# A change to a kernel

A Trainium2 kernel in raw Bass. Each change is traced through the code before it is run; then its result is given, and at the end why.

## The inputs

From the reference program:

~~~python
D_MODEL = 1024
BATCH = 1
SEQ = 256
DEPTH = 2
DEC_BATCH = 8
DEC_SEQ = 1
PAST_LEN = 2048
PAGE_SIZE = 128
N_MIX = 4
N_HEADS = 4
HEAD_DIM = 64
MIX_WIDTH = N_HEADS * HEAD_DIM
RWKV_W_RANK = 64
RWKV_A_RANK = 64
RWKV_G_RANK = 128
RWKV_COLS = 3 * MIX_WIDTH + RWKV_W_RANK + RWKV_A_RANK + RWKV_G_RANK
HGRN_COLS = 4 * MIX_WIDTH
RET_COLS = 4 * MIX_WIDTH
MLSTM_QK = 2 * MIX_WIDTH
MLSTM_COLS = 4 * MIX_WIDTH + 2 * N_HEADS
GATE_COLS = N_MIX * D_MODEL
IN_COLS = RWKV_COLS + HGRN_COLS + RET_COLS + MLSTM_COLS + GATE_COLS
MLSTM_CONV = 4
CHUNK = 64
RET_THETA = 10000.0
PEER_HEADS = 8
PEER_N_KEYS = 128
PEER_N_EXPERTS = PEER_N_KEYS * PEER_N_KEYS
PEER_TOPK = 16
PEER_QDIM = 128
PEER_QHALF = PEER_QDIM // 2
PEER_BLOCK = 256
NORM_EPS = 1e-6
RWKV_GN_EPS = 64e-5
HEAD_NORM_EPS = 1e-5
MASK_NEG = -1e30
LB_FLOOR = 1e-30
kernel_name = 'hybrid_rwkv7_hgrn2_retnet_mlstm_peer_step'
~~~

The reference program's inputs, by name, type and shape:

~~~text
x_prompt: float32 [1, 256, 1024]
x_sample: float32 [8, 1, 1024]
state_rwkv_shift: float32 [2, 8, 1024]
state_rwkv_S: float32 [2, 8, 4, 64, 64]
state_hgrn_S: float32 [2, 8, 4, 64, 64]
state_ret_S: float32 [2, 8, 4, 64, 64]
state_mlstm_conv: float32 [2, 8, 3, 512]
state_mlstm_C: float32 [2, 8, 4, 64, 64]
state_mlstm_n: float32 [2, 8, 4, 64]
state_mlstm_m: float32 [2, 8, 4]
ln1_g: float32 [2, 1024]
w_in: float32 [2, 1024, 8200]
rwkv_mu: float32 [2, 1024]
rwkv_w0: float32 [2, 256]
rwkv_w_up: float32 [2, 64, 256]
rwkv_a0: float32 [2, 256]
rwkv_a_up: float32 [2, 64, 256]
rwkv_g_up: float32 [2, 128, 256]
rwkv_k_k: float32 [2, 256]
rwkv_k_a: float32 [2, 256]
rwkv_r_k: float32 [2, 256]
rwkv_ln_g: float32 [2, 256]
rwkv_ln_b: float32 [2, 256]
hgrn_lb_logits: float32 [2, 256]
hgrn_norm_g: float32 [2, 256]
mlstm_conv_w: float32 [2, 4, 512]
mlstm_conv_b: float32 [2, 512]
mlstm_ig_b: float32 [2, 4]
mlstm_fg_b: float32 [2, 4]
mlstm_norm_g: float32 [2, 256]
w_branch: float32 [2, 4, 256, 1024]
w_out: float32 [2, 1024, 1024]
ln2_g: float32 [2, 1024]
peer_w_q: float32 [2, 1024, 1024]
peer_keys: float32 [2, 8, 2, 128, 64]
peer_u: float32 [2, 16384, 1024]
peer_v: float32 [2, 16384, 1024]
lnf_g: float32 [1024]
~~~

## The kernel

This version passes the check below. Parts that the changes do not touch are left out, as marked.

~~~python
from contextlib import ExitStack
import numpy as np
import concourse.bass as bass
from concourse import mybir
F32 = mybir.dt.float32
U32 = mybir.dt.uint32
ALU = mybir.AluOpType
ACT = mybir.ActivationFunctionType
AX_X = mybir.AxisListType.X
P = 128
D = 1024
KT = D // P
SEQ = 256
NS = 8
N = SEQ + NS
L = 2
H = 4
HD = 64
PR = H // 2
TT = SEQ // P
CH = 64
NCH = SEQ // CH
# ... lines 23 to 27 left out
BLOCK = 2048
N_IN, N_MIXED = 32, 16
N_BLOCKS = N_IN + 4 + 4 + 4
SUB = 16
NSUB = SEQ // SUB
# ... lines 33 to 44 stand in the diff
BIG = 3.0e38
PE_STEPS = ("ket", "vt", "dl", "hy", "lr", "kk", "rk", "tr", "bv", "rot", "if", "rows", "svt", "sa", "po", "mean", "xt")
NORM_EPS, RWKV_EPS, HEAD_EPS = 1e-6, 64e-5, 1e-5
HG, RW, RT, ML = 0, 8, 16, 24
# ... lines 49 to 53 left out
V_F, V_K, V_Q, V_V, V_RW = 0, 3, 6, 9, 12
RW_W, RW_K, RW_R, RW_KK, RW_KKA, RW_V = range(12, 18)
NVEC = 18
NGLA = 12
def constants():
# ... lines 59 to 108 left out
    for pr in range(PR):
# ... lines 110 to 113 left out
    t["eps"] = np.tile([NORM_EPS, RWKV_EPS, HEAD_EPS, 1.0], (P, 1))
    at, n = {}, 0
    for k, v in t.items():
        at[k] = (n, v.shape[1])
        n += v.shape[1]
    return np.concatenate([np.asarray(v, np.float32) for v in t.values()], 1).astype(np.float32), at, n
_, CONST_AT, NCONST = constants()
ARENA = 22352
def build(nc, A, O):
    with ExitStack() as ctx:
# ... lines 124 to 126 left out
        def sem(name, per_layer=True):
            s = ctx.enter_context(nc.semaphore(name))
            if per_layer:
                sems[name] = s
            return s
        x = sb("x", [P, KT, N])
        const = sb("const", [P, NCONST])
# ... lines 134 to 140 left out
        st = sb("st", [P, 4, 16, HD])
        st_n = sb("st_n", [P, 16])
# ... lines 143 to 145 left out
        xn = sb("xn", [P, KT, N])
        ring = sb("ring", [P, 5, BLOCK])
        layer_off = sb("layer_off", [P, 1])
        keyz = sb("keyz", [P, 2, 2, PR, SEQ])
        vpad = sb("vpad", [P, 2, H, 3 * HD])
        upad = sb("upad", [P, H, 3 * HD])
# ... lines 152 to 156 left out
        ps = ctx.enter_context(nc.psum_tensor("ps", [P, 8, 512], F32))
# ... lines 158 to 163 left out
        def carve(*shape, at=None, dt=F32):
            n = int(np.prod(shape))
            if at is None:
                at = top[0]
                top[0] += n
            assert at + n <= ARENA, (at, n)
            v = arena[:, at:at + n]
            if dt != F32:
                v = v.bitcast(dt)
            if len(shape) == 1:
                return v
            names = " ".join(f"d{i}" for i in range(len(shape)))
            return v.rearrange(f"p ({names}) -> p {names}", **{f"d{i}": s for i, s in enumerate(shape)})
        proj = carve(32, N)
        yy = carve(8, N)
# ... lines 179 to 187 left out
        chunk_m = carve(8, 512, at=mix)
# ... lines 189 to 193 left out
        kr = carve(PR, TT, 256)
# ... lines 195 to 227 left out
        gv = carve(NVEC, 16)
        gvv = carve(4, HD)
        big1, big2 = carve(3, 16, HD), carve(16, HD)
        nq = carve(16)
# ... lines 232 to 243 stand in the diff
        eidx = carve(TT, SLOTS)
        gate_w = carve(TT, SLOTS)
# ... lines 246 to 275 left out
        def row(k):
            return low_rows[:, k, :] if k < 4 else ring[:, k - 4, :]
# ... lines 278 to 295 stand in the diff
        row_free = [sem(f"row_free{j}", False) for j in range(SLOT)]
        arrive = sem("arrive", False)
        go = {e: sem(f"go_{e}", False) for e in ("pe", "act", "dve", "pool")}
        def step(name):
            steps = PE_STEPS if name.startswith("pe_") else ACT_STEPS
            return steps.index(name.split("_")[1]) + 1
        def take(e, s, n):
            e.wait_ge(s, n)
            e.sem_clear(s)
        class Own:
            def __init__(self, e, name):
                self.e, self.s, self.n = e, sem(name, False), 0
# ... lines 308 to 320 left out
        def bc(ap, k, shape):
            return ap.unsqueeze(k).to_broadcast(shape)
        @block.sync
        def _(e):
# ... lines 325 to 327 left out
            with e.Fori(0, L) as l:
                def lay(name):
                    return A[name][bass.ds(l, 1)]
                for dst, name in ((par[:, :], "par"), (wa_up[:, :], "wa_up"), (g_up[:, :], "g_up")):
                    e.dma_start(dst, lay(name).rearrange("a p c -> p (a c)")).then_inc(S("sp_par"), 16)
                e.dma_start(w_if[:, :, :].rearrange("p a b -> p (a b)"), lay("w_if").rearrange("a p c -> p (a c)")).then_inc(S("sp_par"), 16)
                for dst, name in ((st[:, :, :, :].rearrange("p a b c -> p (a b c)"), "st"), (st_n[:, :], "st_n"),
                                  (st_shift[:, :, :].rearrange("p a b -> p (a b)"), "st_shift"),
                                  (st_conv[:, :, :, :].rearrange("p a b c -> p (a b c)"), "st_conv"), (m_old[:, :], "m_old")):
                    e.dma_start(dst, lay(name).rearrange("a p c -> p (a c)")).then_inc(S("sp_par"), 16)
                def block_of(j, n):
                    take(e, w_free[j], 1)
                    e.dma_start(ring[:, j, :], A["w"][bass.ds(n, 1)].rearrange("a p c -> p (a c)")).then_inc(w_full[j], 16)
                for n in range(20):
# ... lines 342 to 348 stand in the diff
                e.dma_start(O["scratch"][0:NGLA * NS, :], svt[0:NGLA * NS, :, :].rearrange("p a b -> p (a b)")).then_inc(S("sp_svw"), 16)
                e.dma_start(O["scratch"][NGLA * NS:NVEC * NS, :], svt2[0:(NVEC - NGLA) * NS, :, :].rearrange("p a b -> p (a b)")).then_inc(S("sp_svw"), 16)
                e.wait_ge(S("sp_svw"), 32)
                e.dma_start(gv[:, :, :], O["scratch"].rearrange("(v b) (q k) -> (b q) v k", v=NVEC, k=16)).then_inc(S("sp_svr"), 16)
                for n, v in enumerate((V_V, V_V + 1, V_V + 2, RW_V)):
                    src = O["scratch"][v * NS:(v + 1) * NS, :].rearrange("b (h c) -> (b h) c", c=HD)
                    e.dma_start(gvv[:, n, :], bc(src, 1, [32, 4, HD])).then_inc(S("sp_svr"), 16)
                e.wait_ge(S("dve_shift"), 1)
                e.dma_start(O["shift"][bass.ds(l, 1)].rearrange("a p c -> p (a c)"), out_shift[:, :, :].rearrange("p a b -> p (a b)")).then_inc(S("sp_out"), 16)
# ... lines 358 to 369 stand in the diff
                                  ("st", st[:, :, :, :].rearrange("p a b c -> p (a b c)")), ("st_n", st_n[:, :])):
                    e.dma_start(O[name][bass.ds(l, 1)].rearrange("a p c -> p (a c)"), src).then_inc(S("sp_out"), 16)
                e.wait_ge(S("dve_x"), KT)
                e.dma_start(keys[:, :, :].rearrange("p a b -> p (a b)"), lay("keys").rearrange("a p c -> p (a c)")).then_inc(S("sp_keys"), 16)
                e.wait_ge(S("dve_route"), 2)
# ... lines 375 to 387 left out
                for s in go.values():
                    e.sem_inc(s, 1)
            e.wait_ge(S("dve_xn"), 1)
            e.dma_start(O["y"], xn[:, :, :]).then_inc(S("sp_out"), 16)
            e.wait_ge(S("sp_out"), 16)
        @block.tensor
        def _(e):
            mm = e.matmul
            def bank(b, n=N, lo=0):
                return ps[:, b, lo:lo + n]
            def sum_squares(sq_, k):
                e.wait_ge(S("dve_sq"), k)
                for kt in range(KT):
# ... lines 401 to 407 stand in the diff
                e.wait_ge(S("dve_xn"), 1)
                def column_tile(t):
# ... lines 410 to 413 left out
                    for kt in range(KT):
                        at = b * D + kt * P
                        m = mm(bank(b), ring[:, j, at:at + P], xn[:, kt, :], start=kt == 0, stop=kt == KT - 1)
                    m.then_inc(bank_full[b], 1)
                nothing = C("zero", P)
                by_sub = ps[:, 6, :].rearrange("p (a c w) -> p a c w", a=PR, w=SUB)
                def head_sum(j):
                    e.wait_ge(S("dve_hp"), j + 1)
# ... lines 422 to 428 left out
                for t in range(32):
# ... lines 430 to 457 left out
                    if t == 25:
                        for c in range(1, NSUB):
                            e.wait_ge(S("dve_hs"), c)
                            for h in range(H):
                                pr, q = divmod(h, 2)
                                ch = slice(HD * q, HD * q + HD)
                                m = mm(ps[ch, 6, pr * SEQ + c * SUB:pr * SEQ + c * SUB + SUB], hst[ch, pr, c - 1, :],
# ... lines 465 to 481 stand in the diff
                    mm(bank(2 + pr), wa_up[0:HD, c], proj[0:HD, RW + 6, :], start=True, stop=True)
                    mm(bank(4 + pr), wa_up[HD:P, c], proj[HD:P, RW + 6, :], start=True, stop=True)
                    m = mm(bank(6 + pr), g_up[:, c], proj[:, RW + 7, :], start=True, stop=True)
                m.then_inc(S("pe_step"), 1)
                e.wait_ge(S("dve_kk2"), 1)
# ... lines 487 to 501 stand in the diff
                        for pr in range(PR):
                            m = e.transpose(ps[:, 4 + n, tt * 256 + pr * P:tt * 256 + pr * P + P], src[:, pr, tt * P:tt * P + P], C("ident"))
                m.then_inc(S("pe_step"), 1)
                e.wait_ge(S("pool_kz"), 1)
# ... lines 506 to 516 left out
                for n in range(TT * H):
# ... lines 518 to 523 stand in the diff
                        for h in range(H):
# ... lines 525 to 527 left out
                    for tt in range(TT):
                        e.wait_ge(S("dve_r"), 2 * k + tt + 1)
# ... lines 530 to 532 left out
                        for h in range(H):
                            n = tt * H + h
                            m = mm(bank((7, 0)[tt], P, h * P), rr[:, tt, h, :], xt[:, n, :], start=True, stop=True)
                        m.then_inc(S("pe_p"), 1)
                for c in range(NCH):
                    tt, cp = c // 2, HD * (c % 2)
# ... lines 539 to 569 stand in the diff
                        for tt in range(TT):
# ... lines 571 to 576 stand in the diff
                        b = 6 + h % 2
# ... lines 578 to 583 left out
                    def over_keys(out, late, values):
                        for q, tt in ((0, 0), (0, 1), (1, 1), (1, 0)):
                            h = 2 * pr + q
                            pad = HD - HD * q
# ... lines 588 to 604 left out
                    if mixer:
                        for pr in range(PR):
                            for tt in range(TT):
                                m = mm(bank(6, 1, 256 + pr), ktok[:, tt, pr * P:pr * P + P], C("ones", 1), start=tt == 0, stop=tt == TT - 1)
                    m.then_inc(S("pe_cf"), 1)
                e.wait_ge(S("act_y"), NCH)
                e.wait_ge(S("dve_sbd"), NCH + 1)
# ... lines 612 to 625 stand in the diff
                for h in range(H):
                    mm(bank(h // 2, SEQ, SEQ * (h % 2)), const[0:4, a + h * P:a + h * P + P], rows[0:4, 5, 0:SEQ], start=True, stop=True)
                a = CONST_AT["pairsel"][0]
                for pr in range(PR):
                    mm(bank(2 + pr, 280), const[0:4, a + pr * P:a + pr * P + P], rowx[0:4, 0:280], start=True, stop=True)
# ... lines 631 to 638 stand in the diff
                    e.transpose(ps[0:NGLA * NS, 5, pr * P:pr * P + P], sv[:, pr, 0:NGLA, :].rearrange("p a b -> p (a b)"), C("ident"))
# ... lines 640 to 645 stand in the diff
                e.wait_ge(S("dve_po"), 1)
# ... lines 647 to 665 left out
                for o in range(KT):
# ... lines 667 to 669 left out
                    for m_, b in enumerate(BRANCH_BANKS):
                        take(e, bank_free[b], 1)
                        for k in range(2):
                            at = (o % 2) * D + (2 * m_ + k) * P
# ... lines 674 to 676 left out
                def project(src, tag, done):
                    for o in range(KT):
# ... lines 679 to 683 left out
                        for kt in range(KT):
                            at = (o % 2) * D + kt * P
# ... lines 686 to 691 left out
                for o in range(KT + 1):
                    if o < KT:
# ... lines 694 to 697 left out
                        for kt in range(KT):
                            at = (o % 2) * D + kt * P
# ... lines 700 to 710 left out
                for tt in range(3):
                    for g in range(2):
                        b = 2 + 2 * tt + g
                        for k in range(4):
                            kt = 4 * g + k
# ... lines 716 to 762 left out
        def _(e):
            own = Own(e, "act_own")
            act = e.activation
            def bank(b, n=N, lo=0, p0=0, p1=P):
                return ps[p0:p1, b, lo:lo + n]
            def eps(i):
                a = CONST_AT["eps"][0]
                return const[:, a + i:a + i + 1]
# ... lines 771 to 777 left out
            with e.Fori(0, L) as l:
# ... lines 779 to 793 left out
                for t in range(8, 32):
# ... lines 795 to 813 left out
                    if t == 26:
                        e.wait_ge(S("pe_step"), step("pe_hy"))
                        act(yy[:, 2:4, 0:SEQ], bank(6, 512).rearrange("p (a b) -> p a b", b=SEQ), ACT.Copy).then_inc(S("act_step"), 1)
                        e.wait_ge(S("dve_hs"), NSUB)
# ... lines 818 to 820 left out
                e.sem_inc(S("act_step"), 1)
                e.wait_ge(S("sp_par"), 16 * 9)
# ... lines 823 to 831 stand in the diff
                            e.sem_inc(w_free[g // 2 % 4], 1)
                e.wait_ge(S("dve_xs"), 1)
                act(proj[0:HD, RW + 6, :], proj[0:HD, RW + 6, :], ACT.Tanh)
                act(proj[:, RW + 7, :], proj[:, RW + 7, :], ACT.Sigmoid).then_inc(S("act_step"), 1)
                e.wait_ge(S("pe_step"), step("pe_lr"))
                for pr in range(PR):
                    act(loga[:, pr, :], bank(2 + pr), ACT.Sigmoid, bias=V("w0", pr))
                    act(aa[:, pr, :], bank(4 + pr), ACT.Sigmoid, bias=V("a0", pr)).then_inc(S("act_wa"), 1)
                for pr in range(PR):
                    act(gg[:, pr, :], bank(6 + pr), ACT.Copy).then_inc(S("act_wag"), 1)
                e.wait_ge(S("act_wag"), 2)
                for b in (6, 7):
                    e.sem_inc(bank_free[b], 1)
                e.wait_ge(S("pe_step"), step("pe_kk"))
# ... lines 846 to 858 stand in the diff
                    src = bank(4, 256, 256 * tt)
                    act(vpad[:, tt, :, HD:2 * HD], src.rearrange("p (h c) -> p h c", c=HD), ACT.Copy)
# ... lines 861 to 863 left out
                    i = act(kbt[:, tt, :], bank(6, 256, 256 * tt), ACT.Copy)
                i.then_inc(S("act_step"), 1)
# ... lines 866 to 873 stand in the diff
                        act(vpad[:, tt, :, HD:2 * HD], bank(4, 256, 256 * tt).rearrange("p (h c) -> p h c", c=HD), ACT.Copy)
                    act(ktok[:, :, :].rearrange("p a b -> p (a b)"), bank(5, 512), ACT.Copy).then_inc(S("act_cv"), 1)
# ... lines 876 to 884 left out
                    act(sfin[:, :, :].rearrange("p a b -> p (a b)"), bank(6, 256), ACT.Copy).then_inc(S("act_co"), 1)
                    e.wait_ge(S("act_co"), mixer + 1)
# ... lines 887 to 892 stand in the diff
                act(rows[0:4, 1, :], ps[0:4, 3, 0:N], ACT.Identity, bias=V("fg_b")[0:4, :]).then_inc(S("act_step"), 1)
                e.wait_ge(S("dve_r1"), 1)
                own(act(rows[0:4, 3, :], rows[0:4, 2, :], ACT.Exp, scale=-1.0))
# ... lines 896 to 902 stand in the diff
                    act(dst[:, 0:SEQ], src[:, 0:SEQ], ACT.Silu, bias=V("cb", t))
                    act(dst[:, SEQ:N], src[:, SEQ:288].rearrange("p (b j) -> p b j", j=4)[:, :, 3], ACT.Silu, bias=V("cb", t)).then_inc(S("act_silu"), 1)
                act(out_conv[:, :, 0, :], cpad[:, :, SEQ:SEQ + 3], ACT.Copy)
# ... lines 906 to 912 stand in the diff
                    i = act(fa[:, pr, :], bank(2 + pr, 2 * NS, N), ACT.Exp)
# ... lines 914 to 920 stand in the diff
                act(sv[:, :, V_V + 2, :], proj[:, ML + 4:ML + 6, SEQ:N], ACT.Copy).then_inc(S("act_step"), 1)
                e.wait_ge(S("pe_step"), step("pe_svt"))
                act(svt[0:NGLA * NS, :, :].rearrange("p a b -> p (a b)"), bank(5, 256, p1=NGLA * NS), ACT.Copy)
                act(svt2[0:(NVEC - NGLA) * NS, :, :].rearrange("p a b -> p (a b)"), bank(6, 256, p1=(NVEC - NGLA) * NS), ACT.Copy).then_inc(S("act_step"), 1)
# ... lines 925 to 931 stand in the diff
                gate_tiles(sum(GATES_AT[:3]))
                e.wait_ge(S("dve_yc"), 1)
                act(rs8[:, :, :], yy[:, :, :], ACT.Square).then_inc(S("act_step"), 1)
                gate_tiles(GATES_AT[3])
                for t in range(8):
                    e.wait_ge(S("pe_var"), t + 1)
                    act(fg8[:, t, :], bank(VAR_BANKS[t]), ACT.Sqrt, bias=eps(1 if t < 2 else 2)).then_inc(S("act_var"), 1)
                e.wait_ge(S("act_var"), 8)
                for b in BRANCH_BANKS:
                    e.sem_inc(bank_free[b], 1)
                gate_tiles(32 - EARLY_GATES - sum(GATES_AT))
                root(2, rstd)
                e.wait_ge(S("dve_qz"), 1)
                for o in range(KT + 1):
                    if o < KT:
                        e.wait_ge(S("pe_wq"), o + 1)
                        act(qpe[:, o, :], bank(6 + o % 2, SEQ), ACT.Copy).then_inc(S("act_q"), 1)
                        own_cols = qz[:, o, :].rearrange("p (b h) -> p b h", h=PH)[:, :, o]
                        act(own_cols, bank(6 + o % 2, NS, SEQ), ACT.Copy).then_inc(S("act_q"), 1)
                        if o % 2:
                            e.sem_inc(w_free[o // 2], 1)
                    if o and o % 2 == 0:
                        b = o // 2 - 1
                        e.wait_ge(S("pe_ps"), o)
                        act(sc0[:, 4 * b:4 * b + 4, :].rearrange("p a b -> p (a b)"), bank(b, 512), ACT.Copy).then_inc(S("act_ps"), 1)
# ... lines 957 to 1003 left out
        def _(e):
# ... lines 1005 to 1015 left out
            with e.Fori(0, L) as l:
# ... lines 1017 to 1024 left out
                for j in range(1, SUB):
                    before = sub(HG) if j == 1 else pairs[j - 1]
                    if j > 1:
                        e.wait_ge(S("pool_hg"), j - 1)
                    tt_(pairs[j], before[:, :, :, 1:], sub(HG + 2)[:, :, :, 1:SUB + 1 - j], ALU.mult).then_inc(S("pool_hg"), 1)
# ... lines 1030 to 1032 left out
                by_head(1, kb).then_inc(S("pool_kz"), 1)
                e.wait_ge(S("dve_qk"), 1)
                e.wait_ge(S("pe_cm"), 8)
# ... lines 1036 to 1068 stand in the diff
                    own(e.tensor_copy(ix[:, par, :], src))
                def fetch(par):
# ... lines 1071 to 1074 left out
                for tt in range(TT):
                    e.wait_ge(S("dve_route"), 3 if tt else 1)
# ... lines 1077 to 1087 left out
        def _(e):
            own = Own(e, "dve_own")
            tt_, ts, stt = e.tensor_tensor, e.tensor_scalar, e.scalar_tensor_tensor
            def bank(b, n=N, lo=0, p0=0, p1=P):
                return ps[p0:p1, b, lo:lo + n]
# ... lines 1093 to 1114 left out
            with e.Fori(0, L) as l:
# ... lines 1116 to 1168 left out
                e.tensor_copy(out_shift[:, :, :], raw[:, :, SEQ - 1:N]).then_inc(S("dve_shift"), 1)
# ... lines 1170 to 1194 left out
                e.sem_inc(S("dve_rk"), 1)
# ... lines 1196 to 1237 left out
                e.sem_inc(S("dve_sbd"), 1)
                e.wait_ge(S("act_step"), step("act_bv"))
                for c in range(NCH):
# ... lines 1241 to 1248 left out
                    for pr in range(PR):
                        at = c * CH + CH - 1
                        i = stt(sbd2[:, (c + 1) % 2, pr, :], sb1[:, pr, :], e_b[:, pr, at:at + 1], C("headsum"), ALU.mult, ALU.mult)
                    i.then_inc(S("dve_sbd"), 1)
                e.wait_ge(S("dve_sbd"), NCH + 1)
                e.wait_ge(S("act_y"), NCH)
                e.wait_ge(S("pe_step"), step("pe_rot"))
                for t in range(4):
                    sc_ = 1.0 if t < 2 else HD ** -0.5
                    dst = (qr, kq)[t // 2][:, t % 2, :]
                    stt(u1[:, 0, :], proj[:, RT + t, :], sc_, C("cos"), ALU.mult, ALU.mult)
# ... lines 1260 to 1265 left out
                e.sem_inc(S("dve_qk"), 1)
# ... lines 1267 to 1282 left out
                e.sem_inc(S("dve_r1"), 1)
# ... lines 1284 to 1311 left out
                e.sem_inc(S("dve_rows"), 1)
# ... lines 1313 to 1324 left out
                e.sem_inc(S("dve_dt"), 1)
                e.sem_inc(S("dve_qk"), 1)
                e.wait_ge(S("act_step"), step("act_dt"))
                own(tt_(att, att, bc(C("causal"), 1, [P, H, ATT]), ALU.mult))
                e.tensor_copy(small[:, 16:20], att[:, :, SEQ - 1])
# ... lines 1330 to 1344 stand in the diff
                for q in range(2):
                    p0, p1 = HD * q, HD * q + HD
# ... lines 1347 to 1355 left out
                e.sem_inc(S("dve_yy"), 1)
                e.wait_ge(S("pe_step"), step("pe_mean"))
                for t in (0, 1, 6, 7):
                    i = tt_(yy[:, t, :], yy[:, t, :], bank(t), ALU.subtract)
                own(i)
                e.sem_inc(S("dve_yc"), 1)
                e.wait_ge(S("act_var"), 8)
                e.wait_ge(S("act_step"), step("act_og"))
                own(e.reciprocal(fg8, fg8))
                own(tt_(yy, yy, fg8, ALU.mult))
                for pr in range(PR):
                    i = ts(yy[:, pr, :], yy[:, pr, :], V("ln_g", pr), V("ln_b", pr), ALU.mult, ALU.add)
                    stt(yy[:, 2 + pr, :], yy[:, 2 + pr, :], V("hg", pr), proj[:, HG + 6 + pr, :], ALU.mult, ALU.mult)
                    stt(yy[:, 6 + pr, :], yy[:, 6 + pr, :], V("mg", pr), proj[:, ML + 6 + pr, :], ALU.mult, ALU.mult)
# ... lines 1370 to 1373 left out
                e.sem_inc(S("dve_yn"), 1)
# ... lines 1375 to 1402 left out
                e.sem_inc(S("dve_qz"), 1)
# ... lines 1404 to 1459 left out
                        e.sem_inc(S("dve_route"), 1)
# ... lines 1461 to 1510 left out
OUTS = dict(y=[P, KT * N], shift=[L, P, 8 * (NS + 1)], conv=[L, P, 4 * (NS + 1) * 3], m=[L, 4, NS + 1], st=[L, P, 4 * 16 * HD],
            st_n=[L, P, 16], p_rw=[L, P, 2 * P], p_ret=[L, P, 2 * P], p_ml=[L, P, 2 * P], p_n=[L, P, PR], p_hg=[L, P, PR * HD])
def kernel(**inputs):
# ... lines 1514 to 1560 left out
    feed = dict(
# ... lines 1562 to 1565 left out
        st=per_layer(state),
        st_n=a["state_mlstm_n"].reshape(L, P, 16),
# ... lines 1568 to 1588 left out
    st = o["st"].reshape(L, NS, H, 4, 4, 16, HD).transpose(0, 4, 1, 2, 3, 5, 6).reshape(L, 4, NS, H, HD, HD)
# ... lines 1590 to 1599 left out
~~~

## The check

Each version is built for the chip and then run in the instruction-level simulator with its race detector on. The run must end, and the outputs must be finite and agree with the reference within bounds. A version can fail by a data race, a semaphore race, a deadlock, NaN or inf, wrong values, a read of memory that it has not written, or a refusal by the build. The simulator fills memory that was never written with NaN and refuses most reads of bytes that still belong to an earlier tile.

## Change 1, to the kernel above

~~~diff
--- before.py
+++ after.py
@@ -33,12 +33,13 @@
 SLOT = 8
 PAIRS_AFTER = {9: (0,), 10: (1,), 11: (2,), 12: (3,), 13: (4, 5), 14: (6, 7), 15: (8, 9), 16: (10, 11), 17: (12, 13), 18: (14, 15)}
 ADD_LAG = 3
-EARLY_GATES = 8
+EARLY_GATES = 14
 RWKV_GATES = 4
-GATES_AT = (3, 10, 2, 1)
+CHAIN_GATES = 3
+GATES_AT = (2, 7, 2, 1)
 VAR_BANKS = (0, 1, 4, 5, 6, 7, 0, 1)
 BRANCH_BANKS = (0, 1, 4, 5)
-BRANCH_SLOTS = (4, 0, 1, 2)
+BRANCH_SLOTS = (0, 1, 2, 3)
 STRETCHES = (1, 3, 4, 5, 7, 8, 9, 11, 12, 13, 14, 16)
 EXP_AT = (4, 13)
 ATT = SEQ + P
@@ -232,12 +233,13 @@
         po = carve(4, 2, HD)
         pn = carve(1)
         sa, sab = carve(HD), carve(HD)
-        more_gates = carve(6, N)
         rs8 = carve(8, N, at=mix)
         fg8 = carve(8, N, at=mix + 8 * N)
         merged = carve(8, N, at=mix)
-        used_up = [t for t in range(32) if t not in (HG + 6, HG + 7, RT + 6, RT + 7, ML + 6, ML + 7)]
-        gates = [proj[:, t, :] for t in used_up] + [more_gates[:, t, :] for t in range(32 - len(used_up))]
+        side = ring[:, 4, 0:7 * N].rearrange("p (a b) -> p a b", b=N)
+        used_up = [t for t in range(RW, 32) if t not in (RT + 6, RT + 7, ML + 6, ML + 7)]
+        gates = [proj[:, HG + t, :] for t in range(6)] + [side[:, t, :] for t in range(7)]
+        gates += [proj[:, t, :] for t in used_up[:32 - len(gates)]]
         rstd = yy[:, 0, :]
         top[0] = 0
         xtok = carve(3, D)
@@ -278,18 +280,18 @@
         for name in (
                 "act_co act_cv act_ps act_q act_rt act_silu act_step act_top act_var act_wa act_wag act_y "
                 "dve_att dve_cm dve_cum dve_cv dve_dt dve_hg dve_inv dve_kk2 dve_kr dve_kw dve_mg dve_pm "
-                "dve_hb dve_hk dve_hp dve_ht dve_hs dve_po dve_qk dve_qz dve_r dve_r1 dve_rk dve_route dve_rows dve_sa dve_sbd dve_shift dve_sq dve_sv "
+                "dve_hb dve_hk dve_hp dve_ht dve_hs dve_po dve_qk dve_qz dve_r dve_r1 dve_rk dve_route dve_rows dve_sa dve_sbd dve_shift dve_sq dve_st dve_sv "
                 "dve_top dve_u dve_x dve_xn dve_xs dve_yc dve_yn dve_yy "
                 "pe_cf pe_cm pe_co pe_ctr pe_hh pe_hi pe_ks pe_p pe_ps pe_s pe_sc pe_ss pe_y pe_step pe_t pe_u pe_var pe_wo "
                 "pe_wq dve_hid act_dg pe_acc pe_xa act_acc "
-                "pool_gla pool_hg pool_kz pool_rw pool_sa pool_st "
+                "pool_hg pool_kz "
                 "sp_dfin sp_hfin sp_keys sp_out sp_par sp_rw sp_sr sp_svr sp_svw sp_sw ").split():
             sem(name)
         once = {name: sem(name, False) for name in ("sp_once", "pool_zero", "dve_lb", "act_lb")}
         def S(name):
             return once[name] if name in once else sems[name]
-        w_full = [sem(f"w_full{j}", False) for j in range(5)]
-        w_free = [sem(f"w_free{j}", False) for j in range(5)]
+        w_full = [sem(f"w_full{j}", False) for j in range(4)]
+        w_free = [sem(f"w_free{j}", False) for j in range(4)]
         bank_full = [sem(f"bank_full{j}", False) for j in range(8)]
         bank_free = [sem(f"bank_free{j}", False) for j in range(8)]
         row_full = [sem(f"row_full{j}", False) for j in range(SLOT)]
@@ -342,7 +344,6 @@
                     block_of(n % 4, l * N_BLOCKS + n)
                 e.wait_ge(S("dve_sbd"), NCH + 1)
                 e.dma_start(O["p_rw"][bass.ds(l, 1)].rearrange("a p c -> p (a c)"), sbd[:, :, :].rearrange("p a b -> p (a b)")).then_inc(S("sp_rw"), 16)
-                block_of(4, l * N_BLOCKS + N_IN)
                 for j in range(4):
                     block_of(j, l * N_BLOCKS + N_MIXED + 4 + j)
                 e.wait_ge(S("act_step"), step("act_svt"))
@@ -358,12 +359,12 @@
                 with e.Fori(2, 4) as i:
                     for j in range(4):
                         block_of(j, l * N_BLOCKS + N_MIXED + i * 4 + j)
-                for j in range(3):
-                    block_of(j, l * N_BLOCKS + N_IN + 1 + j)
+                for j in range(4):
+                    block_of(j, l * N_BLOCKS + N_IN + j)
                 for k in range(2):
                     for j in range(4):
                         block_of(j, l * N_BLOCKS + N_IN + 4 + 4 * k + j)
-                e.wait_ge(S("pool_st"), 1)
+                e.wait_ge(S("dve_st"), 1)
                 e.wait_ge(S("act_step"), step("act_conv"))
                 e.wait_ge(S("dve_rows"), 1)
                 for name, src in (("conv", out_conv[:, :, :, :].rearrange("p a b c -> p (a b c)")), ("m", out_m[:, :]),
@@ -401,7 +402,7 @@
                     i = mm(bank(0), C("ones"), sq_[:, kt, :], start=kt == 0, stop=kt == KT - 1)
                 i.then_inc(S("pe_ss"), 1)
             e.wait_ge(S("sp_once"), 48)
-            for j in range(5):
+            for j in range(4):
                 e.sem_inc(w_free[j], 1)
             with e.Fori(0, L) as l:
                 sum_squares(sqs, 1)
@@ -465,17 +466,26 @@
                                        eb[ch, pr, c * SUB:c * SUB + SUB], start=False, stop=False, skip_group_check=True)
                         mm(bank(6, 512), nothing, const[:, 0:512], start=False, stop=True, skip_group_check=True).then_inc(S("pe_step"), 1)
                 e.wait_ge(S("sp_par"), 16 * 9)
-                gate = iter(range(32))
-                def gate_tiles(n, banks=2):
-                    for g in [next(gate) for _ in range(n)]:
-                        b, j = banks + g % 2, g // 2 % 4
-                        if g % 2 == 0:
-                            take(e, w_full[j], 16)
+                products = iter([(g, kt) for g in range(32) for kt in range(KT)])
+                def gate_products(n, banks):
+                    for g, kt in [next(products) for _ in range(n)]:
+                        b, j = banks[g % 2], g // 2 % 4
+                        if kt == 0:
+                            if g % 2 == 0:
+                                take(e, w_full[j], 16)
+                            take(e, bank_free[b], 1)
+                        at = (g % 2) * D + kt * P
+                        m = mm(bank(b), ring[:, j, at:at + P], xn[:, kt, :], start=kt == 0, stop=kt == KT - 1)
+                        if kt == KT - 1:
+                            m.then_inc(bank_full[b], 1)
+                def gate_tiles(n, banks=(2, 3)):
+                    gate_products(n * KT, banks)
+                def open_banks(*banks):
+                    for b in banks:
+                        e.sem_inc(bank_free[b], 1)
+                def close_banks(*banks):
+                    for b in banks:
                         take(e, bank_free[b], 1)
-                        for kt in range(KT):
-                            at = (g % 2) * D + kt * P
-                            m = mm(bank(b), ring[:, j, at:at + P], xn[:, kt, :], start=kt == 0, stop=kt == KT - 1)
-                        m.then_inc(bank_full[b], 1)
                 e.wait_ge(S("act_step"), step("act_lr"))
                 for pr in range(PR):
                     c = slice(pr * P, pr * P + P)
@@ -487,15 +497,14 @@
                 for pr in range(PR):
                     m = mm(bank(pr), C("headsum"), t1[:, pr, :], start=True, stop=True)
                 m.then_inc(S("pe_step"), 1)
-                gate_tiles(RWKV_GATES // 2, 6)
+                gate_tiles(RWKV_GATES // 2, (6, 7))
                 e.wait_ge(S("act_wag"), 2)
                 e.wait_ge(S("dve_rk"), 1)
                 for pr in range(PR):
                     m = mm(bank(2 + pr), C("headsum"), t1[:, pr, :], start=True, stop=True)
                 m.then_inc(S("pe_step"), 1)
-                gate_tiles(RWKV_GATES // 2, 6)
-                for b in (6, 7):
-                    take(e, bank_free[b], 1)
+                gate_tiles(RWKV_GATES // 2, (6, 7))
+                close_banks(6, 7)
                 e.wait_ge(S("dve_kr"), 1)
                 for n, src in enumerate((proj[:, RW + 4:RW + 6, :], al, kb)):
                     for tt in range(TT):
@@ -518,6 +527,11 @@
                     tt, h = divmod(n, H)
                     m = mm(bank(2, HD, tt * 256 + h * HD), chunk_m[:, n, 256:384], vpad[:, tt, h, HD:2 * HD], start=True, stop=True)
                 m.then_inc(S("pe_step"), 1)
+                for tt in range(TT):
+                    for pr in range(PR):
+                        for q in range(2):
+                            mm(bank(1, P, tt * SEQ + pr * P), vpad[:, tt, 2 * pr + q, HD - HD * q:3 * HD - HD * q], chunk_m[:, tt * H + 2 * pr + q, 384:512],
+                               start=q == 0, stop=False, skip_group_check=True)
                 for k in range(6):
                     for tt in range(TT):
                         e.wait_ge(S("dve_inv"), max(2 * k + tt, 1))
@@ -539,31 +553,32 @@
                     e.wait_ge(S("dve_sbd"), c + 1)
                     if c == 0:
                         e.wait_ge(S("dve_inv"), 13)
+                        open_banks(7, 0)
                     now = sbd2[:, c % 2, :, :]
                     for pr in range(PR):
                         m = mm(bank(3, P, pr * P), kr[:, pr, tt, 0:P], now[:, pr, :], start=True, stop=True)
                     m.then_inc(S("pe_ks"), 1)
+                    gate_products(4, (7, 0))
                     e.wait_ge(S("dve_pm"), c + 1)
                     for h in range(H):
                         m = mm(bank(4, HD, h * HD), xt[:, tt * H + h, :], pm[:, h * HD:h * HD + HD], start=True, stop=True)
                     m.then_inc(S("pe_u"), 1)
+                    gate_products(CHAIN_GATES * KT // NCH - 4, (7, 0))
                     e.wait_ge(S("dve_u"), c + 1)
                     for pr in range(PR):
                         out = bank(6, P, pr * P)
                         mm(out, alt[:, tt, pr * P:pr * P + P], upad[:, 2 * pr:2 * pr + 2, HD:2 * HD], start=True, stop=False)
                         m = mm(out, kbt[:, tt, pr * P:pr * P + P], vc[:, c, pr * P:pr * P + P], start=False, stop=True)
                     m.then_inc(S("pe_s"), 1)
-                    if c:
-                        e.wait_ge(S("act_y"), c)
                     for pr in range(PR):
-                        out = bank(5, CH, pr * CH)
-                        mm(out, now[:, pr, :], kr[:, pr, tt, P + cp:P + cp + CH], start=True, stop=False)
+                        out = bank(1, CH, tt * SEQ + pr * P + cp)
+                        mm(out, now[:, pr, :], kr[:, pr, tt, P + cp:P + cp + CH], start=False, stop=False, skip_group_check=True)
                         for q in range(2):
                             n = tt * H + 2 * pr + q
-                            pad = slice(HD - HD * q, 3 * HD - HD * q)
-                            mm(out, upad[:, 2 * pr + q, pad], chunk_m[:, n, P + cp:P + cp + CH], start=False, stop=False)
-                            m = mm(out, vpad[:, tt, 2 * pr + q, pad], chunk_m[:, n, 384 + cp:384 + cp + CH], start=False, stop=q == 1)
+                            m = mm(out, upad[:, 2 * pr + q, HD - HD * q:3 * HD - HD * q], chunk_m[:, n, P + cp:P + cp + CH],
+                                   start=False, stop=q == 1, skip_group_check=True)
                     m.then_inc(S("pe_y"), 1)
+                close_banks(7, 0)
                 def causal(mixer, q_, k_tiles, v_tiles):
                     e.wait_ge(S("dve_qk"), mixer + 1)
                     for n, src in enumerate((v_tiles, k_tiles)):
@@ -571,6 +586,7 @@
                             for pr in range(PR):
                                 m = e.transpose(ps[:, 4 + n, tt * 256 + pr * P:tt * 256 + pr * P + P], src[:, pr, tt * P:tt * P + P], C("ident"))
                     m.then_inc(S("pe_ctr"), 1)
+                    close_banks(6, 7)
                     e.wait_ge(S("pool_kz"), mixer + 2)
                     for h in range(H):
                         pr, q = divmod(h, 2)
@@ -612,14 +628,15 @@
                 for t in range(4):
                     m = mm(bank(t), C("rot"), proj[:, RT + t, :], start=True, stop=True)
                 m.then_inc(S("pe_step"), 1)
+                open_banks(6, 7)
+                gate_tiles(1, (6, 7))
                 causal(0, qr, kq, proj[:, RT + 4:RT + 6, :])
                 for g in range(2):
                     for kt in range(KT):
                         m = mm(ps[0:4, 2 + g, 0:N], w_if[:, kt, 4 * g:4 * g + 4], xn[:, kt, :], start=kt == 0, stop=kt == KT - 1)
                 m.then_inc(S("pe_step"), 1)
-                gate_tiles(EARLY_GATES - RWKV_GATES, 6)
-                for b in (6, 7):
-                    take(e, bank_free[b], 1)
+                gate_tiles(EARLY_GATES - RWKV_GATES - CHAIN_GATES - 3, (6, 7))
+                close_banks(6, 7)
                 e.wait_ge(S("dve_rows"), 1)
                 e.wait_ge(S("act_co"), 1)
                 a = CONST_AT["rowsel"][0]
@@ -631,8 +648,12 @@
                 for tt in range(TT):
                     m = e.transpose(ps[:, 4, tt * H:tt * H + H], rows[0:4, 6, tt * P:tt * P + P], C("ident")[0:4, 0:4])
                 m.then_inc(S("pe_step"), 1)
+                open_banks(6, 7)
+                gate_tiles(1, (6, 7))
                 e.wait_ge(S("act_step"), step("act_em"))
                 causal(1, qr, kq, proj[:, ML + 4:ML + 6, :])
+                open_banks(7)
+                gate_tiles(1, (6, 7))
                 e.wait_ge(S("dve_sv"), 1)
                 e.wait_ge(S("act_step"), step("act_sv"))
                 for pr in range(PR):
@@ -640,6 +661,7 @@
                     m = e.transpose(ps[0:(NVEC - NGLA) * NS, 6, pr * P:pr * P + P], sv[:, pr, NGLA:NVEC, :].rearrange("p a b -> p (a b)"), C("ident"))
                 m.then_inc(S("pe_step"), 1)
                 gate_tiles(GATES_AT[0])
+                close_banks(7)
                 e.wait_ge(S("dve_sa"), 1)
                 mm(bank(7, HD), C("quads"), sa, start=True, stop=True).then_inc(S("pe_step"), 1)
                 gate_tiles(GATES_AT[1])
@@ -823,9 +845,9 @@
                 act(sv[:, :, V_Q, :], proj[:, HG:HG + 2, SEQ:N], ACT.Copy)
                 act(sv[:, :, V_V, :], proj[:, HG + 4:HG + 6, SEQ:N], ACT.Copy)
                 gate = iter(range(32))
-                def gate_tiles(n, banks=2):
+                def gate_tiles(n, banks=(2, 3)):
                     for g in [next(gate) for _ in range(n)]:
-                        b = banks + g % 2
+                        b = banks[g % 2]
                         take(e, bank_full[b], 1)
                         act(gates[g], bank(b), ACT.Sigmoid if g >= EARLY_GATES else ACT.Copy).then_inc(bank_free[b], 1)
                         if g % 2:
@@ -846,13 +868,13 @@
                 for pr in range(PR):
                     i = act(t1[:, pr, :], bank(pr), ACT.Sqrt)
                 i.then_inc(S("act_step"), 1)
-                gate_tiles(RWKV_GATES // 2, 6)
+                gate_tiles(RWKV_GATES // 2, (6, 7))
                 e.wait_ge(S("dve_cum"), 1)
                 act(e_b[:, :, :], al[:, :, :], ACT.Exp)
                 act(e_n[:, :, :], al[:, :, :], ACT.Exp, scale=-1.0)
                 act(e_p[:, :, :], kb[:, :, :], ACT.Exp).then_inc(S("act_step"), 1)
                 act(sv[:, :, RW_W, :], loga[:, :, SEQ:N], ACT.Exp).then_inc(S("act_step"), 1)
-                gate_tiles(RWKV_GATES // 2, 6)
+                gate_tiles(RWKV_GATES // 2, (6, 7))
                 e.wait_ge(S("pe_step"), step("pe_tr"))
                 e.wait_ge(S("pool_kz"), 1)
                 for tt in range(TT):
@@ -866,8 +888,11 @@
                 e.wait_ge(S("pe_step"), step("pe_bv"))
                 act(bv[:, :, :].rearrange("p a b -> p (a b)"), bank(2, 512), ACT.Copy).then_inc(S("act_step"), 1)
                 for c in range(NCH):
+                    if c:
+                        gate_tiles(1, (7, 0))
                     e.wait_ge(S("pe_y"), c + 1)
-                    act(yy[:, 0:2, c * CH:c * CH + CH], bank(5, 2 * CH).rearrange("p (a b) -> p a b", b=CH), ACT.Copy).then_inc(S("act_y"), 1)
+                    y = bank(1, 256, c // 2 * SEQ).rearrange("p (a b) -> p a b", b=P)
+                    act(yy[:, 0:2, c * CH:c * CH + CH], y[:, :, c % 2 * CH:c % 2 * CH + CH], ACT.Copy).then_inc(S("act_y"), 1)
                 def causal(mixer):
                     e.wait_ge(S("pe_ctr"), mixer + 1)
                     for tt in range(TT):
@@ -887,6 +912,7 @@
                     e.dma_start(O["p_ret" if not mixer else "p_ml"][bass.ds(l, 1)].rearrange("a p c -> p (a c)"), sfin[:, :, :].rearrange("p a b -> p (a b)")).then_inc(S("sp_dfin"), 16)
                     if mixer:
                         e.dma_start(O["p_n"][bass.ds(l, 1)].rearrange("a p c -> p (a c)"), nfin).then_inc(S("sp_dfin"), 16)
+                gate_tiles(1, (6, 7))
                 causal(0)
                 e.wait_ge(S("pe_step"), step("pe_if"))
                 act(rows[0:4, 0, :], ps[0:4, 2, 0:N], ACT.Identity, bias=V("ig_b")[0:4, :])
@@ -896,7 +922,7 @@
                 act(rows[0:4, 3, :], rows[0:4, 3, :], ACT.Ln, bias=const[0:4, CONST_AT["eps"][0] + 3:CONST_AT["eps"][0] + 4]).then_inc(S("act_step"), 1)
                 for b in (6, 7):
                     e.sem_inc(bank_free[b], 1)
-                gate_tiles(2, 6)
+                gate_tiles(2, (6, 7))
                 e.wait_ge(S("dve_cv"), 1)
                 for t in range(4):
                     dst, src = (qr, kq)[t // 2][:, t % 2, :], cv[:, t, :]
@@ -906,7 +932,7 @@
                 for t in range(4):
                     i = act(out_conv[:, t, 1:NS + 1, :], cpad[:, t, SEQ + 3:].rearrange("p (b j) -> p b j", j=4)[:, :, 1:4], ACT.Copy)
                 i.then_inc(S("act_step"), 1)
-                gate_tiles(EARLY_GATES - RWKV_GATES - 2, 6)
+                gate_tiles(EARLY_GATES - RWKV_GATES - CHAIN_GATES - 5, (6, 7))
                 e.wait_ge(S("pe_step"), step("pe_rows"))
                 for pr in range(PR):
                     act(emk[:, pr, :], bank(2 + pr), ACT.Exp, scale=-1.0)
@@ -914,7 +940,9 @@
                 i.then_inc(S("act_step"), 1)
                 e.wait_ge(S("dve_dt"), 1)
                 act(att[:, :, :], att[:, :, :], ACT.Exp).then_inc(S("act_step"), 1)
+                gate_tiles(1, (6, 7))
                 causal(1)
+                gate_tiles(1, (6, 7))
                 e.wait_ge(S("dve_sv"), 1)
                 e.wait_ge(S("sp_dfin"), 48)
                 act(sv[:, :, V_V + 1, :], proj[:, RT + 4:RT + 6, SEQ:N], ACT.Copy)
@@ -925,7 +953,8 @@
                 act(proj[:, HG + 6:HG + 8, :], proj[:, HG + 6:HG + 8, :], ACT.Silu)
                 act(proj[:, RT + 6:RT + 8, :], proj[:, RT + 6:RT + 8, :], ACT.Silu)
                 act(proj[:, HG:HG + 6, :], proj[:, HG:HG + 6, :], ACT.Sigmoid)
-                act(proj[:, RW:RW + EARLY_GATES - 6, :], proj[:, RW:RW + EARLY_GATES - 6, :], ACT.Sigmoid)
+                act(side, side, ACT.Sigmoid)
+                act(gates[13], gates[13], ACT.Sigmoid)
                 act(proj[:, ML + 6:ML + 8, :], proj[:, ML + 6:ML + 8, :], ACT.Sigmoid).then_inc(S("act_step"), 1)
                 for b in (2, 3):
                     e.sem_inc(bank_free[b], 1)
@@ -1036,33 +1065,6 @@
                 by_head(0, kq[:, :, 0:SEQ]).then_inc(S("pool_kz"), 1)
                 e.wait_ge(S("dve_qk"), 2)
                 by_head(1, kq[:, :, 0:SEQ]).then_inc(S("pool_kz"), 1)
-                e.wait_ge(S("sp_svr"), 16 * 5)
-                e.wait_ge(S("sp_par"), 16 * 9)
-                rw = st[:, 3, :, :]
-                def over_v(v, n=1):
-                    return bc(gv[:, v:v + n, :], 3, [P, n, 16, HD]) if n > 1 else bc(gv[:, v, :], 2, [P, 16, HD])
-                own(tt_(big2, rw, over_v(RW_KK), ALU.mult))
-                e.sem_inc(S("pool_sa"), 1)
-                gla = st[:, 0:3, :, :]
-                own(tt_(gla, gla, over_v(V_F, 3), ALU.mult))
-                for m in range(3):
-                    i = tt_(big1[:, m, :, :], over_v(V_K + m), bc(gvv[:, m, :], 1, [P, 16, HD]), ALU.mult)
-                own(i)
-                own(tt_(gla, gla, big1, ALU.add))
-                own(tt_(big1, gla, over_v(V_Q, 3), ALU.mult))
-                own(tt_(st_n[:, :], st_n[:, :], gv[:, V_F + 2, :], ALU.mult))
-                own(tt_(st_n[:, :], st_n[:, :], gv[:, V_K + 2, :], ALU.add))
-                own(tt_(nq, st_n[:, :], gv[:, V_Q + 2, :], ALU.mult))
-                e.sem_inc(S("pool_gla"), 1)
-                own(tt_(rw, rw, over_v(RW_W), ALU.mult))
-                e.wait_ge(S("dve_sa"), 2)
-                own(tt_(big2, over_v(RW_KKA), bc(sab, 1, [P, 16, HD]), ALU.mult))
-                own(tt_(rw, rw, big2, ALU.add))
-                own(tt_(big2, over_v(RW_K), bc(gvv[:, 3, :], 1, [P, 16, HD]), ALU.mult))
-                own(tt_(rw, rw, big2, ALU.add))
-                own(tt_(big2, rw, over_v(RW_R), ALU.mult))
-                e.sem_inc(S("pool_st"), 1)
-                e.sem_inc(S("pool_rw"), 1)
                 e.wait_ge(S("act_ps"), 6)
                 own.clear()
                 def indices(par, src):
@@ -1330,15 +1332,34 @@
                 own(e.tensor_copy(small[:, 20:24], att[:, :, ATT - 1]))
                 causal(1, lambda tt: small[:, 16 + 4 * tt:20 + 4 * tt])
                 e.sem_inc(S("dve_sv"), 1)
-                e.wait_ge(S("pool_sa"), 1)
+                e.wait_ge(S("sp_svr"), 16 * 5)
+                rw, gla = st[:, 3, :, :], st[:, 0:3, :, :]
+                def over_v(v, n=1):
+                    return bc(gv[:, v:v + n, :], 3, [P, n, 16, HD]) if n > 1 else bc(gv[:, v, :], 2, [P, 16, HD])
+                own(tt_(big2, rw, over_v(RW_KK), ALU.mult))
                 e.tensor_reduce(sa, big2.rearrange("p k v -> p v k"), AX_X, ALU.add).then_inc(S("dve_sa"), 1)
+                tt_(rw, rw, over_v(RW_W), ALU.mult)
+                tt_(gla, gla, over_v(V_F, 3), ALU.mult)
+                for m in range(3):
+                    i = tt_(big1[:, m, :, :], over_v(V_K + m), bc(gvv[:, m, :], 1, [P, 16, HD]), ALU.mult)
+                own(i)
+                own(tt_(gla, gla, big1, ALU.add))
                 e.wait_ge(S("pe_step"), step("pe_sa"))
-                ts(sab, bank(7, HD), -1.0, None, ALU.mult).then_inc(S("dve_sa"), 1)
-                e.wait_ge(S("pool_gla"), 1)
+                own(ts(sab, bank(7, HD), -1.0, None, ALU.mult))
+                e.wait_ge(S("dve_sa"), 1)
+                own(tt_(big2, over_v(RW_KKA), bc(sab, 1, [P, 16, HD]), ALU.mult))
+                own(tt_(rw, rw, big2, ALU.add))
+                own(tt_(big2, over_v(RW_K), bc(gvv[:, 3, :], 1, [P, 16, HD]), ALU.mult))
+                tt_(rw, rw, big2, ALU.add)
+                own(tt_(st_n[:, :], st_n[:, :], gv[:, V_F + 2, :], ALU.mult))
+                own(tt_(st_n[:, :], st_n[:, :], gv[:, V_K + 2, :], ALU.add))
+                tt_(big1, gla, over_v(V_Q, 3), ALU.mult)
+                own(tt_(nq, st_n[:, :], gv[:, V_Q + 2, :], ALU.mult))
+                own(tt_(big2, rw, over_v(RW_R), ALU.mult))
+                e.sem_inc(S("dve_st"), 1)
                 for m in range(3):
                     e.tensor_reduce(po[:, m, 0, :], big1[:, m, :, :].rearrange("p k v -> p v k"), AX_X, ALU.add)
                 e.tensor_reduce(pn, nq, AX_X, ALU.add)
-                e.wait_ge(S("pool_rw"), 1)
                 own(e.tensor_reduce(po[:, 3, 0, :], big2.rearrange("p k v -> p v k"), AX_X, ALU.add))
                 e.tensor_copy(po[:, :, 1, :], po[:, :, 0, :]).then_inc(S("dve_po"), 1)
                 e.wait_ge(S("pe_step"), step("pe_po"))
~~~

### Trace

1. Inventory, in diff order.
 - Constants: EARLY_GATES 8→14, new CHAIN_GATES 3, GATES_AT (2,7,2,1), BRANCH_SLOTS (0,1,2,3).
 - Arena: `more_gates` goes; `side` is ring slot 4; the `gates` list is reordered.
 - Semaphores: `dve_st` is added, four pool_* are dropped, w_full and w_free shrink to 4.
 - SP: slot 4 block dropped, four blocks N_IN+j on slots 0..3, and a wait on `dve_st`.
 - PE: `gate_products`, `open_banks`, `close_banks`; v products go early into bank 1; chain gates use banks 7 and 0; y accumulates in bank 1; the `act_y` wait is removed; single gate tiles surround both causal calls.
 - ACT: matching gate tiles, y read from bank 1, Sigmoid over `side` and `gates[13]`.
 - Pool: the state update is removed. DVE: the state update is added.

2. Gate count. RWKV takes g0..3. The chain runs 4 chunks × (4 + 3·8/4−4 = 2) = 24 products, which is g4, g5, g6. One tile before causal 0 is g7. Then 14−4−3−3 = 4 tiles give g8..11, then g12 and g13. ACT does 4, 3 (c = 1, 2, 3), 1, 2, 14−4−3−5 = 2, 1, 1 = 14. The rest is 12 in GATES_AT and 6 at the end, 32 on both sides.

3. Can the chain deadlock? `banks[g % 2]` of (7, 0) puts g4 in 7, g5 in 0, g6 in 7. `open_banks(7, 0)` sets each free to 1. PE finishes g4 in chunk 1 (6+2), g5 in chunk 2 (12+4 = 16), and g6 in chunk 3 (24). ACT takes g4 after act_y for chunk 0 and frees bank 7 without needing chunk 2. g6 starts late in chunk 2 with that token. `close_banks(7, 0)` takes one token from each. No cycle appears.

4. Banks 6 and 7 later. After open(6,7), g7 uses 7 and `close_banks(6, 7)` in `causal` takes both. ACT frees both after the Ln, g8..11 run, and they are closed again. Open(6,7), g12 in 6, closed in causal 1. `open_banks(7)`, g13 in 7, closed after GATES_AT[0], before `mm(bank(7, HD), C("quads"), ...)`. The tokens balance.

5. Ring slots. Gate tiles consume 16 blocks of two, N_MIXED..N_MIXED+15. SP loads 16..19, then 20..23, then `e.Fori(2, 4)` gives 24..31. The branch blocks follow on slots 0..3, and BRANCH_SLOTS names those. Loads of 20..23 need frees from g1, g3, g5, g7, all before g8. The `dve_sbd` wait ahead of them is met by the chain, which needs only blocks 16..19.

6. Space and gate destinations. `side` is 7·264 = 1848 of 2048 floats. g0..5 land in proj[HG..HG+5], g6..12 in `side`, and g13 in used_up[0] = proj[RW]. Does g13 overwrite a live r tile? Earlier, g6 went to this tile, also before ACT's `dve_sv` wait, and from a position no later; the move is later in time. For g4 and g5, now earlier, `act(sv[:, :, V_V, :], proj[:, HG + 4:HG + 6, ...])` precedes on the same engine; the other HG readers are partly left out. The Sigmoid groups cover g0..5, g6..12 and g13 exactly.

7. DVE state update. big2 is formed under `own`, and the `dve_sa` wait at 1 closes its reuse after the reduction. `tt_(rw, rw, over_v(RW_W), ...)` is followed by `own(i)`, a later completion on the strict-FIFO engine, before rw is read again. The last rw add is followed by owned st_n work before `big2 = rw * RW_R`. big1, nq and big2 complete before the reductions through the final own. SP's `dve_st` wait follows that increment. Pool's `sp_svr` wait moved to DVE; its `sp_par` wait did not, and whether DVE waited earlier lies in left-out lines. ACT waits for it before `act_step` values that DVE awaits, which orders it.

8. The removed `act_y` wait. ACT reads chunk c from bank 1 while PE may go on to write chunk c+1 in bank 1. Columns are tt·256 + pr·128 + cp: chunk 0 uses 0..63 and 128..191; chunk 1 uses 64..127 and 192..255. The bytes differ, yet the bank and quadrants are the same. The Trainium skill's PSUM page says collisions go by bank and quadrant. No printed line orders ACT's read of c before PE's write of c+1: PE waits on dve_sbd, dve_pm and dve_u, with that DVE loop partly left out. In time, the next y write comes only after pe_ks, pe_u and pe_s with their DVE replies, so actual overlap is unlikely. This stays a possible conflict.

9. What do the early v products leave in bank 1? The code is `mm(bank(1, P, tt * SEQ + pr * P), ..., start=q == 0, stop=False, skip_group_check=True)`. The four column groups are 0..127, 128..255, 256..383 and 384..511, all in one 2 KiB bank and all on 128 output partitions.
 - tt=0, pr=0: q=0 starts and sets bits on 0..127; q=1 adds there.
 - tt=0, pr=1: q=0 has start=True. The PSUM page says that this clears the bits of the whole 2 KiB bank on every quadrant written, keeping data. Bits remain only on 128..255; q=1 adds there.
 - tt=1, pr=0: start clears again; bits only on 256..383.
 - tt=1, pr=1: start clears again; bits only on 384..511.
 After the loop the data of all four groups is right, but three groups have clear bits.

10. The first y product at c=0, pr=0 is `mm(out, now[:, pr, :], kr[...], start=False, stop=False, ...)` on columns 0..63. Their bits are clear, so it overwrites and the v contribution is lost. The two upad products then add, since the bits are now set. pr=1 loses columns 128..191 alike. At c=1, columns 64..127 and 192..255 are lost. At c=2 and c=3, pr=0 (256..383) loses its v part, while pr=1 (384..511) keeps it.

11. Could something restore the bits or the term? No start=False product over the three cleared groups of bank 1 follows the last start before the chain in printed lines; k-loop lines 525..532 are partly left out, and any use of bank 1 there would destroy more. The old code added `vpad` times chunk_m 384 columns inside each chunk; that product is gone, so nothing adds the term again. `skip_group_check` only silences a check. The values stay finite, because the overwrite puts real products there.

12. Weighing. The lost in-chunk v term affects three quarters of the RWKV prompt output in every layer on every schedule, and reaches y. The unordered ACT read against PE's write in bank 1 is the rival if bank sharing is judged by ordering alone. The bit clearing is certain, so wrong finite values are the forecast.

Verdict before the run: it gives wrong values (chance of passing: 17 in 100).

### Result

The version failed with a data race.

~~~text
PsumBankConflict: PSUM bank conflict (core 0): PE WRITE(ps) and the earlier Activation READ(ps) both use PSUM bank 1, partitions 0-31, and nothing orders them: the earlier instruction is Activation instruction #91 and engine PE is only synchronized with Activation instructions through #90.
Prior Instruction I-2761 : ACT Activation wait:S[pe_y]>=1 out=[dt.float32@arena_set+8448:[[22352, 128], [264, 2], [1, 64]]] in=[dt.float32@ps_set+512:[[4096, 128], [128, 2], [1, 64]], 0, 1, 0] func=ActivationFunctionType.Copy  update:S[act_y]++1
Current Instruction I-1490 :  PE Matmult out=[dt.float32@ps_set+576:[[4096, 128], [1, 64]]] in=[dt.float32@arena_set+18944:[[22352, 128], [1, 64]], dt.float32@arena_set+22080:[[22352, 128], [1, 128]]] start_tensor_calc=False stop_tensor_calc=False tile_size=(128, 128) tile_position=(0, 0) 
~~~

## Trying a fix

Step 8 found this: Activation #91 copies chunk 0 from ps_set+512, bank 1, while PE's `now` product for chunk 1 writes ps_set+576, same bank. The repair needs PE's `act_y` wait back. Steps 9 and 10 give the hidden second fault, the repeated `start`; it is mended too.

~~~diff
--- before.py
+++ after.py
@@ -528,9 +528,10 @@
                     m = mm(bank(2, HD, tt * 256 + h * HD), chunk_m[:, n, 256:384], vpad[:, tt, h, HD:2 * HD], start=True, stop=True)
                 m.then_inc(S("pe_step"), 1)
+                mm(bank(1, 512), nothing, const[:, 0:512], start=True, stop=False, skip_group_check=True)
                 for tt in range(TT):
                     for pr in range(PR):
                         for q in range(2):
                             mm(bank(1, P, tt * SEQ + pr * P), vpad[:, tt, 2 * pr + q, HD - HD * q:3 * HD - HD * q], chunk_m[:, tt * H + 2 * pr + q, 384:512],
-                               start=q == 0, stop=False, skip_group_check=True)
+                               start=False, stop=False, skip_group_check=True)
                 for k in range(6):
                     for tt in range(TT):
@@ -571,4 +572,6 @@
                         m = mm(out, kbt[:, tt, pr * P:pr * P + P], vc[:, c, pr * P:pr * P + P], start=False, stop=True)
                     m.then_inc(S("pe_s"), 1)
+                    if c:
+                        e.wait_ge(S("act_y"), c)
                     for pr in range(PR):
                         out = bank(1, CH, tt * SEQ + pr * P + cp)
~~~

The wait orders each bank 1 read before the next chunk's writes. It closes no cycle: `act_y` 2 needs g4, complete in chunk 1, and `act_y` 3 needs g5, complete in chunk 2, both before PE's matching wait. One zero product starts the whole bank, so every v and y product adds. The remaining risk is a race in the moved state update or later gate tiles, whose neighbours are partly left out. Chance of passing: 77 in 100.

The patched version passed the check.

The run confirms that the restored `act_y` wait and the zero product together pass; neither hunk was run alone, so the loss found in steps 9 and 10 is not proven by a run, and the patched version was not run on a chip. The wait cures the conflict. It gives up the overlap of a chunk's y products with ACT's copy of the chunk before, and keeps the early v products and the chain gates.

## Why change 1 failed

The deciding rule is in the message and in the Trainium skill's PSUM page: guard by bank × quadrant, not by address. Before the change, `if c: e.wait_ge(S("act_y"), c)` held chunk c's first write to bank 5 until ACT had read chunk c−1.

For the clear bits the rule is the same page's zero region: a start clears the bits of the whole bank in the quadrants it writes.

A chip has no arbiter either: actual overlap raises `PSUM_COLLISION` and can corrupt data. How often these two would overlap was not run.

The trace in hindsight. Step 8 found the exact pair, then called it "a possible conflict" because "actual overlap is unlikely". Step 12 repeated that by making it a rival "if bank sharing is judged by ordering alone". The check runs with a race detector and fails a version for a data race, so the missing order is a failure whether or not the accesses overlap in time. It is also met at chunk 1, before outputs are compared. The removed wait and the chunk 1 write were both printed. Part of DVE's chunk loop was left out, so the printed lines alone could not exclude an order through it; the message does, since PE was synchronized with Activation only through #90.

Steps 9 and 10 stand on the PSUM page's zero-region rule. No run reached that comparison with the repeated `start` in place.

To carry over. When a change drops a wait because a reader and a writer on different engines now use different columns, check whether they still share a PSUM bank and quadrant. If nothing orders them, count it as a certain race for this checker and rank it by where it is met, ahead of wrong values seen only at the end.
